# A change to a kernel

A Trainium2 kernel in raw Bass for eight cores. Each change is traced through the code before it is run; then its result is given, and at the end why.

## The inputs

From the reference program:

~~~python
D_MODEL = 1024
BATCH = 16
SEQ = 2048
DEPTH = 2
N_MIXERS = 2
N_HGRN_LAYERS = (DEPTH + N_MIXERS - 1) // N_MIXERS
N_CONV_LAYERS = DEPTH // N_MIXERS
MEM_LEN = 256
HGRN_HEADS = 8
HGRN_DIM = D_MODEL // HGRN_HEADS
HGRN_CHUNK = 64
CONV_WIDTH = 31
XATTN_HEADS = 4
XATTN_DIM = D_MODEL // XATTN_HEADS
D_FF = 2816
RMS_EPS = 1e-6
LN_EPS = 1e-5
kernel_name = "hgrn2_conformer_conv_interleaved_macaron_memxattn"
def setup_inputs(seed: int = 0) -> dict:
    key = jax.random.key(seed)
    ks = iter(jax.random.split(key, 40))
    D, F, L = D_MODEL, D_FF, DEPTH
    nA, nB = N_HGRN_LAYERS, N_CONV_LAYERS
    def w(shape, fan_in):
        return jax.random.normal(next(ks), shape, jnp.float32) * (fan_in ** -0.5)
    def gain(shape):
        return 1.0 + 0.02 * jax.random.normal(next(ks), shape, jnp.float32)
    def bias(shape):
        return 0.02 * jax.random.normal(next(ks), shape, jnp.float32)
    return {
        "x": jax.random.normal(next(ks), (BATCH, SEQ, D), jnp.float32),
        "mem": jax.random.normal(next(ks), (BATCH, MEM_LEN, D), jnp.float32),
        "ffn1_norm": gain((L, D)),
        "ffn1_w_in": w((L, D, 2 * F), D),
        "ffn1_w_out": w((L, F, D), F),
        "mix_norm": gain((L, D)),
        "hgrn_w_in": w((nA, D, 4 * D), D),
        "hgrn_head_norm": gain((nA, D)),
        "hgrn_w_out": w((nA, D, D), D),
        "hgrn_lb_logits": 0.1 * jax.random.normal(next(ks), (nA + 1, D), jnp.float32),
        "conv_w_in": w((nB, D, 2 * D), D),
        "conv_b_in": bias((nB, 2 * D)),
        "conv_dw": w((nB, CONV_WIDTH, D), CONV_WIDTH),
        "conv_dw_b": bias((nB, D)),
        "conv_ln_g": gain((nB, D)),
        "conv_ln_b": bias((nB, D)),
        "conv_w_out": w((nB, D, D), D),
        "conv_b_out": bias((nB, D)),
        "xattn_norm": gain((L, D)),
        "xattn_wq": w((L, D, D), D),
        "xattn_wkv": w((L, D, 2 * D), D),
        "xattn_wo": w((L, D, D), D),
        "ffn2_norm": gain((L, D)),
        "ffn2_w_in": w((L, D, 2 * F), D),
        "ffn2_w_out": w((L, F, D), F),
        "mem_norm": gain((D,)),
        "final_norm": gain((D,)),
    }
~~~

## The kernel

This version passes the check below. Parts that the changes do not touch are left out, as marked.

~~~python
import numpy as np
import concourse.bass as bass
import concourse.mybir as mybir
from concourse.bass_utils import run_bass_kernel_spmd
F32 = mybir.dt.float32
BF16 = mybir.dt.bfloat16
AF = mybir.ActivationFunctionType
ALU = mybir.AluOpType
D = 1024
KC = 8
FF = 2816
FC = 22
# ... lines 13 to 16 left out
RMS_EPS = 1e-6
# ... lines 18 to 22 left out
ENGS = ("pe", "act", "dve", "pool", "sp")
class Bank:
    __slots__ = ("vid", "i", "n", "lo")
    def __init__(self, vid, n, lo):
        self.vid = vid
        self.i = None
# ... lines 29 to 37 stand in the diff
    TBL_COST = 1300.0
    TBL_AGE = 6000.0
    TBL_LOOK = 1300.0
    def __init__(self):
        self.ops = []
# ... lines 43 to 46 left out
    def bank(self, n=1, lo=0):
# ... lines 48 to 50 left out
    def op(self, eng, fn, reads=(), writes=(), dma=False, d=None, nbytes=0, tbl=None, part=False, after=(), brk=False):
        idx = len(self.ops)
        deps = set(after)
        bank = None
        for k in reads:
            w = self.last_w.get(k)
            if w is not None:
                deps.add(w)
            if k[0] == "ps":
                bank = k[1]
                self.bank_ops.setdefault(bank, []).append(idx)
        for k in writes:
            w = self.last_w.get(k)
            if w is not None:
                deps.add(w)
            deps.update(self.readers.get(k, ()))
            if k[0] == "ps":
                bank = k[1]
# ... lines 69 to 77 stand in the diff
        for k in writes:
            self.last_w[k] = idx
            self.readers[k] = set()
        return idx
    def schedule(self):
        import heapq
        ops = self.ops
        node_of = [0] * len(ops)
        nodes = []
        cur_pe = None
        for i, o in enumerate(ops):
            if o["eng"] == "pe" and cur_pe is not None and o["bank"] == nodes[cur_pe]["bank"] and not o["brk"]:
                n = cur_pe
                nodes[n]["ops"].append(i)
            else:
                n = len(nodes)
                nodes.append(dict(eng=o["eng"], ops=[i], bank=o["bank"], pri=i, tbl=o["tbl"], load=None))
                if o["eng"] == "pe":
                    cur_pe = n
            node_of[i] = n
        for n in nodes:
            n["succ"] = []
            n["ndep"] = 0
            n["ready"] = 0.0
        for ni, n in enumerate(nodes):
            pred = {node_of[d] for i in n["ops"] for d in ops[i]["deps"]}
# ... lines 104 to 112 left out
        pe_nodes = [ni for ni, n in enumerate(nodes) if n["eng"] == "pe"]
        oldest = 0
        def holds(ni, b):
            stack = [x for x in bank_nodes[b] if x != ni and not nodes[x]["sched"]]
            seen = set(stack)
            while stack:
                x = stack.pop()
                if nodes[x]["eng"] == "pe":
                    return True
                for p in nodes[x]["pred"]:
                    if p != ni and p not in seen and not nodes[p]["sched"]:
                        seen.add(p)
# ... lines 125 to 129 left out
        ready = {e: [] for e in ENGS}
        future = {e: [] for e in ENGS}
        order = {e: [] for e in ENGS}
        for ni, n in enumerate(nodes):
            if n["ndep"] == 0:
                heapq.heappush(future[n["eng"]], (0.0, ni))
# ... lines 136 to 139 left out
        while left:
            best = None
            for e in ENGS:
                if ready[e]:
# ... lines 144 to 150 left out
            assert best is not None, "schedule: nothing is ready"
            t, e = best
            while future[e] and future[e][0][0] <= t:
                _, ni = heapq.heappop(future[e])
                heapq.heappush(ready[e], (nodes[ni]["pri"], ni))
# ... lines 156 to 159 left out
            if e == "act" and ready[e]:
                cand = sorted(ready[e])
                ok = [c for c in cand if nodes[c[1]]["tbl"] in (None, table)]
                first = cand[0]
                fit = ok[0] if ok else None
                if fit is not None and fit != first and t - nodes[first[1]]["ready"] > self.TBL_AGE:
                    fit = None
                if fit is None:
                    odd = next(c for c in cand if c not in ok)
                    soon = [c for c in future[e] if nodes[c[1]]["tbl"] == table and c[0] <= t + self.TBL_LOOK]
                    if soon and not ok and t - nodes[odd[1]]["ready"] <= self.TBL_AGE:
# ... lines 171 to 176 left out
                ready[e].remove(fit)
                heapq.heapify(ready[e])
                pick = fit[1]
            while ready[e] and pick is None:
                pri, ni = heapq.heappop(ready[e])
                n = nodes[ni]
                b = n["bank"]
                if e == "pe" and b is not None and b.i is None:
# ... lines 185 to 194 left out
                    if holds(ni, b):
# ... lines 196 to 200 left out
                        holders.add(b)
                    k = min(cand, key=lambda q: phys[q]["free"])
# ... lines 203 to 210 left out
            for h in held:
                heapq.heappush(ready[e], h)
            if pick is None:
                nxt = [phys[k]["free"] for k in range(self.NBANK) if phys[k]["busy"] is None and phys[k]["free"] > t]
                nxt += [future[x][0][0] for x in ENGS if future[x] and future[x][0][0] > t]
                nxt += [tfree[x] for x in ENGS if x != e and (ready[x] or future[x]) and tfree[x] > t]
# ... lines 217 to 221 left out
            dur = sum(ops[i]["d"] for i in n["ops"]) + switch
            end = tpick + dur
            tfree[e] = end
            if ops[n["ops"][0]]["dma"]:
                nb = ops[n["ops"][0]]["nbytes"]
                dma_free = max(dma_free, end) + nb / self.DMA_BW
                done = dma_free + self.DMA_LAT
            else:
                done = end + (self.PE_LAT if e == "pe" else self.XLAT)
            n["done"] = done
            n["sched"] = True
            n["start"] = tpick
            order[e].extend(n["ops"])
            left -= 1
            b = n["bank"]
            if b is not None:
                bank_left[b] -= 1
                if bank_left[b] == 0:
                    k = b.i
                    holders.discard(b)
                    for q in range(k, k + b.n):
                        phys[q]["busy"] = None
                        phys[q]["free"] = max(nodes[x]["done"] for x in bank_nodes[b])
                        phys[q]["prev"] = b
# ... lines 246 to 252 stand in the diff
            for q in prev:
                ops[nodes[ni]["ops"][0]]["deps"].update(self.bank_ops[q])
        for n in nodes:
            ops[n["ops"][0]]["load"] = n["load"]
        self.order = order
        self.span = max(n["done"] for n in nodes)
        self.nodes = nodes
        return order
    def emit(self, sems, dma_sems):
        ops = self.ops
        order = self.schedule()
        prev = None
        for i in order["pool"]:
            if not ops[i]["dma"]:
                if prev is not None and (ops[i]["part"] or ops[prev]["part"]):
                    ops[i]["deps"].add(prev)
# ... lines 269 to 273 left out
        for i, o in enumerate(ops):
            for d in o["deps"]:
                p = ops[d]
                if p["eng"] == o["eng"] and not p["dma"]:
                    assert pos[d] < pos[i]
                    if p["eng"] == "pe":
                        continue
                p["need"] = True
        for i, o in enumerate(ops):
            last = {}
            for d in o["deps"]:
                p = ops[d]
                if p["dma"]:
                    continue
                if p["eng"] == "pe" and o["eng"] == "pe":
                    continue
                e = p["eng"]
                if e not in last or pos[d] > pos[last[e]]:
                    last[e] = d
            o["ldeps"] = list(last.values()) + [d for d in o["deps"] if ops[d]["dma"]]
            for d in last.values():
                ops[d]["signal"] = True
# ... lines 296 to 298 left out
        slot_rr = {"sp": 0, "pool": 0}
        for e in ENGS:
            for i in order[e]:
                o = ops[i]
                if o["dma"]:
                    s = slot_rr[e] % half + (0 if e == "sp" else half)
# ... lines 305 to 307 left out
                    o["sem"] = ("dma", s)
                    o["val"] = slot_cnt[s]
                elif o["signal"]:
                    cnt[e] += 1
                    o["sem"] = ("eng", e)
# ... lines 313 to 316 left out
        def semobj(s):
            return dma_sems[s[1]] if s[0] == "dma" else sems[s[1]]
        def run(eng_name, eng):
            waited = {}
            for i in order[eng_name]:
                o = ops[i]
                if o.get("load"):
                    eng.preload_act_table_set(o["load"])
                need = {}
                for d in o["ldeps"]:
                    p = ops[d]
# ... lines 328 to 330 left out
                if o["dma"] and o["prev"] > 0:
# ... lines 332 to 334 left out
                for s, v in need.items():
                    if waited.get(s, 0) >= v:
                        continue
                    eng.wait_ge(semobj(s), v)
                    waited[s] = v
                ins = o["fn"](eng)
                if o["dma"]:
# ... lines 342 to 344 left out
            for i in order[eng_name]:
                o = ops[i]
                if o["dma"]:
                    s = o["sem"]
                    if waited.get(s, 0) < o["val"]:
                        eng.wait_ge(semobj(s), o["val"])
# ... lines 351 to 364 left out
    def keys(self, lo=0, hi=None):
        hi = self.n if hi is None else hi
        b0 = self.off + lo * self.esz
        b1 = self.off + hi * self.esz
        return [("pg", i) for i in range(b0 // PG, (b1 - 1) // PG + 1)]
# ... lines 370 to 384 left out
def build(T=2048, NSEQ=2, stages=None, dump=None):
# ... lines 386 to 392 left out
    x_d = din("x", [NSEQ, T, D])
    mem_d = din("mem", [NSEQ, MEM, D])
    ffn_norm_d = [din("ffn1_norm", [2, D]), din("ffn2_norm", [2, D])]
    ffn_win_d = [din("ffn1_w_in", [2, FC, 128, 2048]), din("ffn2_w_in", [2, FC, 128, 2048])]
    ffn_wout_d = [din("ffn1_w_out", [2, FC, 128, D]), din("ffn2_w_out", [2, FC, 128, D])]
    mix_norm_d = din("mix_norm", [2, D])
    hg_win_d = din("hgrn_w_in", [KC, 128, 4 * KC * 128])
    vec_d = din("vecs_in", [128, 64])
    hg_wout_d = din("hgrn_w_out", [1, D, D])
# ... lines 402 to 404 left out
    cv_bout_d = din("conv_b_out", [1, D])
    xa_norm_d = din("xattn_norm", [2, D])
# ... lines 407 to 409 left out
    mem_norm_d = din("mem_norm", [D])
    fin_norm_d = din("final_norm", [D])
    y_d = nc.dram_tensor("y", [NSEQ, T, D], F32, kind="ExternalOutput").ap()
# ... lines 413 to 417 left out
    with es:
        def sb(name, shape, dt):
            return es.enter_context(nc.sbuf_tensor(name, list(shape), dt))
        h = sb("h", [128, NT, D], F32)
        arena = sb("arena", [128, ARENA_B // 4], F32)
        gB = sb("gB", [128, 2, D], F32)
        hn_tok = sb("hn_tok", [128, 2, D], BF16)
        junk = sb("junk", [128, D], BF16)
        ident = sb("ident", [128, 128], BF16)
        ones = sb("ones", [128, 128], BF16)
        maskT = sb("maskT", [128, 128], BF16)
        stat = sb("stat", [128, 3, 32], F32)
# ... lines 430 to 433 left out
        mhalf = sb("mhalf", [128, 4], F32)
        ps = es.enter_context(nc.psum_tensor("ps", [128, 8, 512], F32))
# ... lines 436 to 438 left out
        P = Prog()
        CV = Carver(arena, ARENA_B)
# ... lines 441 to 446 left out
        memt_buf = ABuf(arena, ARENA_B - 8192, 2 * D, F32)
        memt = memt_buf.ap.rearrange("p (t d) -> p t d", d=D)
        V_L0, V_L1, V_HN, V_BA, V_BG, V_DWB, V_LNG, V_LNB, V_LB, V_NHO, V_MID, V_LHO = range(12)
        def psk(b):
            return [("ps", b)]
        def psb(b):
            return ps[:, b.i, :]
        def psb16(b):
            return ps[:, b.i, :].bitcast(BF16)
        def load_x_tile(sq, tt, after=()):
            return P.op("sp", lambda e: e.dma_start(out=h[:, tt, :], in_=x_d[sq, tt * 128:(tt + 1) * 128, :]), writes=[("h", tt)], dma=True, nbytes=1 << 19, after=after)
        P.op("pool", lambda e: e.memset(identf[:], 0.0), writes=identf_b.keys(), d=280)
        P.op("pool", lambda e: e.affine_select(out=identf[:], in_=identf[:], pattern=[[-1, 128]], compare_op=ALU.not_equal, fill=1.0, base=0, channel_multiplier=1), reads=identf_b.keys(), writes=identf_b.keys(), d=280)
        P.op("pool", lambda e: e.tensor_copy(out=ident[:], in_=identf[:]), reads=identf_b.keys(), writes=["ident"], d=280)
# ... lines 461 to 465 left out
        P.op("pool", lambda e: e.memset(mhalf[:], -0.5), writes=["mhalf"], d=100)
        def load_gain(slot, src, after=()):
            P.op("sp", lambda e: e.dma_start(out=gB[:, slot, :], in_=src.partition_broadcast(128)), writes=[("gB", slot)], dma=True, nbytes=1 << 19, after=after)
        gslot = [0]
        early = stages and stages[0] == "ffn1_0"
        x_at = [load_x_tile(0, 0)]
        if early:
            g_first = gslot[0] % 2
            gslot[0] += 1
# ... lines 475 to 484 stand in the diff
            load_gain(g, gain_src, after)
            return g
        def tile_rstd(tt):
            norm_stats(h[:, tt, :], tt, [("h", tt)])
            rstd_of(tt, 1, tt)
# ... lines 490 to 492 left out
        def norm_block(blk, g, skip_rstd=False):
            if not skip_rstd:
                block_rstd(blk)
            for tt in range(blk * 4, blk * 4 + 4):
                s = tt % 2
                P.op("dve", lambda e, tt=tt, s=s: e.scalar_tensor_tensor(out=hn_tok[:, s, :], in0=h[:, tt, :], scalar=stat[:, 2, tt:tt + 1], in1=gB[:, g, :], op0=ALU.mult, op1=ALU.mult),
                     reads=[("h", tt), ("rstd", tt), ("gB", g)], writes=[("hn_tok", s)], d=1280)
# ... lines 500 to 506 stand in the diff
                else:
                    fn = lambda e, tt=tt, b=b: e.tensor_copy(out=hnT[:, :, tt * 128:(tt + 1) * 128], in_=psb16(b).rearrange("p (c t) -> p c t", t=128))
                P.op(eng, fn, d=(1060 if eng == "act" else 700), reads=psk(b), writes=[k for c in range(KC) for k in hnT_buf.keys(c * T + tt * 128, c * T + (tt + 1) * 128)])
        fin_stage = [ABuf(arena, HNT_B + i * 4096, D, F32) for i in range(6)]
        def final_block(blk, g, sq_i):
            for tt in range(blk * 4, blk * 4 + 4):
                fs = fin_stage[tt % 3 + (3 if tt >= NT // 2 else 0)]
                tile_rstd(tt)
                P.op("dve", lambda e, tt=tt, fs=fs: e.scalar_tensor_tensor(out=fs.ap, in0=h[:, tt, :], scalar=stat[:, 2, tt:tt + 1], in1=gB[:, g, :], op0=ALU.mult, op1=ALU.mult),
                     reads=[("h", tt), ("rstd", tt), ("gB", g)], writes=fs.keys(), d=1280)
                P.op("sp", lambda e, tt=tt, fs=fs: e.dma_start(out=y_d[sq_i, tt * 128:(tt + 1) * 128, :], in_=fs.ap), reads=fs.keys(), writes=[("y", sq_i, tt)], dma=True, nbytes=1 << 19)
                if sq_i + 1 < NSEQ:
                    load_x_tile(sq_i + 1, tt)
        def hnT_keys(blk):
            if blk not in hk_cache:
                hk_cache[blk] = [k for c in range(KC) for k in hnT_buf.keys(c * T + blk * 512, c * T + (blk + 1) * 512)]
            return hk_cache[blk]
        hk_cache = {}
        def wload(dst_ap, src_ap, wkeys, after=()):
            return P.op("pool", lambda e: e.dma_start(out=dst_ap, in_=src_ap), writes=wkeys, dma=True, nbytes=int(np.prod(dst_ap.shape)) * 4, after=after)
        def add_to_h(tt, half, b):
            P.op("dve", lambda e: e.tensor_tensor(out=h[:, tt, half * 512:(half + 1) * 512], in0=psb(b), in1=h[:, tt, half * 512:(half + 1) * 512], op=ALU.add),
                 reads=psk(b) + [("h", tt)], writes=[("h", tt)])
        SUPERS = [4, 4, 2, 4, 4, 4]
        class Ffn:
            def __init__(self, which, layer, ends=(False, False)):
# ... lines 533 to 542 left out
                for j, (k, p) in enumerate(order):
                    c0 = sum(SUPERS[:k])
                    if j == 0 or order[j - 1][0] != k:
                        base = len(self.seq)
                        self.seq += range(c0, c0 + SUPERS[k])
# ... lines 548 to 551 left out
                self.wo = [CV.take(D, BF16) for _ in range(4)]
                self.act = [CV.take(2 * 512, BF16) for _ in range(6)]
                self.snap = [CV.take(512, F32) for _ in range(6)]
                self.sg = [CV.take(512, BF16) for _ in range(4)]
                self.up = [CV.take(512, BF16) for _ in range(2)]
# ... lines 557 to 574 left out
            def mix(self):
                c = self.mixed
                if c >= len(self.seq):
                    return
                self.mixed += 1
                u = self.wu[c % 4]
# ... lines 581 to 587 stand in the diff
            t0, t1 = 2 * p, 2 * p + 1
            tb = [(b.ap.rearrange("p (k n) -> p k n", n=512), b.keys()) for b in F.tb[p]]
            b11, b12, b21, b22 = x_half(0, t0), x_half(0, t1), x_half(1, t0), x_half(1, t1)
            for o, i0, i1 in ((tb[0], b12, b11), (b12, b22, b12), (tb[1], b22, tb[0]), (tb[2], b21, tb[1])):
                P.op("dve", lambda e, o=o, i0=i0, i1=i1: e.tensor_tensor(out=o[0], in0=i0[0], in1=i1[0], op=ALU.subtract), reads=i0[1] + i1[1], writes=o[1], d=1200)
        def emit_ffn(which, layer, hook, F=None):
# ... lines 594 to 598 left out
            def blk_mm(bank, ui, slot, x, start):
                u = F.wu[ui]
                for k in range(4):
                    P.op("pe", lambda e, bank=bank, k=k: e.matmul(psb(bank), lhsT=u.ap[:, slot * 512 + k * 128:slot * 512 + (k + 1) * 128], rhs=x[0][:, k, :], start=(start and k == 0), stop=(k == 3), skip_group_check=not start),
                         reads=u.keys(slot * 512, (slot + 1) * 512) + x[1], writes=psk(bank), brk=(k == 0))
            def snap(bank, s):
                P.op("act", lambda e: e.activation(out=s.ap, in_=psb(bank), func=AF.Copy), reads=psk(bank), writes=s.keys())
            def add(bank, s, o):
                P.op("dve", lambda e: e.tensor_tensor(out=o.ap, in0=psb(bank), in1=s.ap, op=ALU.add), reads=psk(bank) + s.keys(), writes=o.keys())
# ... lines 608 to 611 left out
            def make(i):
# ... lines 613 to 616 left out
                q.sg = [F.sg[(i % 2) * 2 + j] for j in range(2)]
                q.up = F.up[i % 2]
# ... lines 619 to 627 left out
            def period(q, m):
# ... lines 629 to 636 left out
                if m:
                    add(m.E, m.snap[2], m.up)
                if q:
                    prod(q, 2, q.B, True)
                    add(q.B, q.snap[0], q.snap[0])
                    silu(q.snap[0], q.sg[0])
                    prod(q, 6, q.A, False)
                    snap(q.A, q.snap[1])
                if m:
                    prod(m, 4, m.A, False)
                    P.op("dve", lambda e: e.tensor_tensor(out=m.act.ap[:, 0:512], in0=psb(m.A), in1=m.sg[0].ap, op=ALU.mult), reads=psk(m.A) + m.sg[0].keys(), writes=m.act.keys(0, 512))
# ... lines 648 to 654 stand in the diff
                bo = P.bank()
                n = len(members)
                for j, (c, act) in enumerate(members):
                    wo = F.wo[c % 4]
                    P.op("pe", lambda e, j=j, wo=wo, act=act: e.matmul(psb(bo), lhsT=act.ap[:, t8 * 128:(t8 + 1) * 128], rhs=wo.ap[:, half * 512:(half + 1) * 512], start=(j == 0), stop=(j == n - 1)),
                         reads=act.keys(t8 * 128, (t8 + 1) * 128) + wo.keys(half * 512, (half + 1) * 512), writes=psk(bo))
                P.op("dve", lambda e: e.scalar_tensor_tensor(out=h[:, tt, half * 512:(half + 1) * 512], in0=psb(bo), scalar=0.5, in1=h[:, tt, half * 512:(half + 1) * 512], op0=ALU.mult, op1=ALU.add),
                     reads=psk(bo) + [("h", tt)], writes=[("h", tt)])
# ... lines 663 to 687 left out
            for i in range(len(sets) + 1):
                q = make(i) if i < len(sets) else None
                if q is not None and q.p not in mixed_x:
                    mixed_x.add(q.p)
# ... lines 692 to 709 left out
        def emit_xattn(layer, hook):
# ... lines 711 to 715 left out
            wq = CV.take(KC * D, BF16)
            wo = CV.take(KC * D, BF16)
            kT = CV.take(KC * MEM, BF16)
            vsb = CV.take(2 * D, BF16)
# ... lines 720 to 722 left out
            rB = [CV.take(512, F32) for _ in range(2)]
# ... lines 724 to 726 left out
            vv = vsb.ap.rearrange("p (t n) -> p t n", n=D)
# ... lines 728 to 735 left out
            for i in range(4):
                wv = wkv[i % 2].ap.rearrange("p (k n) -> p k n", n=512)
                if i < 2:
                    for c4 in range(4):
                        b = P.bank()
                        for k in range(KC):
                            P.op("pe", lambda e, b=b, k=k, c4=c4, wv=wv: e.matmul(ps[:, b.i, 0:MEM], lhsT=wv[:, k, c4 * 128:(c4 + 1) * 128], rhs=memnT[:, k, :], start=(k == 0), stop=(k == KC - 1)),
                                 reads=wkv[i % 2].keys() + ["memnT"], writes=psk(b), d=110)
                        P.op("act", lambda e, b=b, c=i * 4 + c4: e.activation(out=kTv[:, c, :], in_=ps[:, b.i, 0:MEM], func=AF.Copy, scale=float(256 ** -0.5)), reads=psk(b), writes=kT.keys())
                else:
                    for mt in range(2):
                        b = P.bank()
                        for k in range(KC):
                            P.op("pe", lambda e, b=b, k=k, mt=mt, wv=wv: e.matmul(psb(b), lhsT=memnT[:, k, mt * 128:(mt + 1) * 128], rhs=wv[:, k, :], start=(k == 0), stop=(k == KC - 1)),
# ... lines 750 to 817 left out
        def emit_conv(hook):
# ... lines 819 to 825 left out
            WI = EX + 20480
# ... lines 827 to 836 left out
            wi = [at(WI + i * 4096, 2 * KC * 128, BF16) for i in range(2)]
            sb4 = [(q.ap, q.keys()) for q in [at(SB + i * 1024, 512, BF16) for i in range(3)]] + [(junk[:, 0:512], ["junk"])]
# ... lines 839 to 843 left out
            def pair(ap):
                return ap.rearrange("p (a n) -> p a n", n=256)
# ... lines 846 to 849 left out
            def u2v(c, blk):
# ... lines 851 to 853 left out
                return pair(q.ap), q.keys()
# ... lines 855 to 868 left out
            def bout_add(tt):
                P.op("pool", lambda e: e.tensor_tensor(out=h[:, tt, :], in0=h[:, tt, :], in1=gB[:, g, :], op=ALU.add), reads=[("h", tt), ("gB", g)], writes=[("h", tt)], d=2360)
            def load_wi(c):
                wload(wi[c % 2].ap, cv_win_d[c], wi[c % 2].keys())
            def exq(c, qd):
# ... lines 874 to 877 left out
                q = wi[0] if qd == 1 else ex[qd - 2]
# ... lines 879 to 886 left out
            for i in range(2):
                P.op("pool", lambda e, i=i: e.memset(uP[i].ap.rearrange("p (j b) -> p j b", b=RL)[:, :, 0:1], 0.0), writes=uP[i].keys() + [("upb", i, k) for k in range(NB)], d=130)
            def glu(c, blks):
                v = wi[c % 2].ap.rearrange("p (a k n) -> p a k n", a=2, n=128)
                upv = uP[c % 2].ap.rearrange("p (j b) -> p j b", b=RL)
                for blk in blks:
                    bg = P.bank()
                    ba = P.bank()
                    for (bb, a) in ((bg, 1), (ba, 0)):
                        for k in range(KC):
                            P.op("pe", lambda e, bb=bb, a=a, k=k, blk=blk: e.matmul(psb(bb), lhsT=v[:, a, k, :], rhs=hnT[:, k, blk * 512:(blk + 1) * 512], start=(k == 0), stop=(k == KC - 1)),
                                 reads=wi[c % 2].keys() + hnT_keys(blk), writes=psk(bb))
                    s = us[(c * NB + blk) % 3]
                    z = (c * NB + blk) % 2
                    P.op("act", lambda e, bg=bg, s=s: e.activation(out=s.ap, in_=psb(bg), func=AF.Sigmoid, bias=vecs[:, V_BG, c:c + 1]), reads=psk(bg) + [("vec", V_BG)], writes=s.keys(), tbl=SIGM, d=690)
                    P.op("dve", lambda e, ba=ba, s=s: e.scalar_tensor_tensor(out=s.ap, in0=psb(ba), scalar=vecs[:, V_BA, c:c + 1], in1=s.ap, op0=ALU.add, op1=ALU.mult),
# ... lines 903 to 909 stand in the diff
            def conv(c, blks):
                b = P.bank(n=4)
                up = uP[c % 2]
                lo, n = blks[0] * 16, len(blks) * 16
                for qd in range(4):
                    ea, ek = exq(c, qd)
                    ev = ea.rearrange("p (j w n) -> p j w n", w=2, n=128)
                    for jj in range(8):
                        j = qd * 8 + jj
                        for w in range(2):
                            pos = j * NBK % 512 + lo
                            cl[0] = P.op("pe", lambda e, jj=jj, j=j, w=w, ev=ev, pos=pos: e.matmul(ps[:, b.i + j * NBK // 512, pos:pos + n], lhsT=ev[:, jj, w, :], rhs=up.ap[:, j * RL + 1 - w + lo:j * RL + 1 - w + lo + n], start=(w == 0), stop=(w == 1)),
                                 reads=ek + up.keys() + [("upb", c % 2, k) for k in range(max(0, blks[0] - 1), blks[-1] + 1)], writes=psk(b), d=30, brk=(jj == 0 and w == 0), after=tuple(cl) if j + w == 0 and cl[0] else ())
# ... lines 923 to 926 left out
                def src():
                    return ps[:, b.i:b.i + 4, :].rearrange("p a n -> p (a n)")[:, 0:32 * NBK].rearrange("p (j b) -> p b j", b=NBK)
# ... lines 929 to 938 left out
                for i, (fn, bb) in enumerate(((AF.Identity, bs), (AF.Square, bq))):
                    for blk in blks:
                        o = sb4[(i * k + blk) % 4]
                        P.op("act", lambda e, blk=blk, fn=fn, o=o: e.activation(out=pair(o[0]), in_=u2v(c, blk)[0], func=fn, bias=vecs[:, V_DWB, c:c + 1]), reads=u2v(c, blk)[1] + [("vec", V_DWB)], writes=o[1], d=710)
                    for blk in blks:
                        o = sb4[(i * k + blk) % 4]
                        P.op("pe", lambda e, bb=bb, blk=blk, o=o: e.matmul(ps[32 * blk:32 * (blk + 1), bb.i, :], lhsT=ones[:, 0:32], rhs=o[0], start=(c == 0), stop=(c == KC - 1)),
# ... lines 946 to 954 left out
            def ln(hf):
                r0, r1 = 32 * HALF[hf][0], 32 * (HALF[hf][-1] + 1)
                (m, mk), (v, vk) = lnbuf(6, hf), lnbuf(7, hf)
                P.op("act", lambda e: e.activation(out=m[r0:r1, :], in_=ps[r0:r1, bs.i, :], func=AF.Copy, scale=1.0 / D), reads=psk(bs), writes=mk)
                P.op("dve", lambda e: e.tensor_tensor(out=v[r0:r1, :], in0=m[r0:r1, :], in1=m[r0:r1, :], op=ALU.mult), reads=mk, writes=vk, d=600)
                P.op("dve", lambda e: e.scalar_tensor_tensor(out=v[r0:r1, :], in0=ps[r0:r1, bq.i, :], scalar=1.0 / D, in1=v[r0:r1, :], op0=ALU.mult, op1=ALU.subtract), reads=psk(bq) + vk, writes=vk)
                P.op("act", lambda e: e.activation(out=v[r0:r1, :], in_=v[r0:r1, :], func=AF.Ln, bias=LN_EPS), reads=vk, writes=vk, tbl=LNEXP)
                P.op("act", lambda e: e.activation(out=v[r0:r1, :], in_=v[r0:r1, :], func=AF.Exp, scale=-0.5), reads=vk, writes=vk, tbl=LNEXP)
            def outp(blk):
# ... lines 964 to 966 left out
                br = P.bank()
                for sr, sk, bb in ((m, mk, bm), (v, vk, br)):
                    P.op("pe", lambda e, sr=sr, bb=bb: e.matmul(psb(bb), lhsT=avg32[rows, :].to_broadcast([32, 128]), rhs=sr[rows, :], start=True, stop=True), reads=sk + ["avg32"], writes=psk(bb), d=870)
                rB, rBk = hv(4, blk)
                P.op("act", lambda e: e.activation(out=rB, in_=pair(psb(br)), func=AF.Copy), reads=psk(br), writes=rBk)
                for c in range(KC):
                    n, nk = u2v(c, blk)
                    y, yk = yv(c, blk)
# ... lines 975 to 981 stand in the diff
                for half in range(2):
                    banks = [P.bank() for _ in range(4)]
                    steps = [(c, t4) for c in range(KC) for t4 in range(4)] if blk % HB == 0 else [(c, t4) for t4 in range(4) for c in range(KC)]
                    for c, t4 in steps:
                        y, yk = yv(c, blk)
                        w, wk = woutv[half][c // 4]
                        P.op("pe", lambda e, b=banks[t4], c=c, t4=t4, y=y, w=w: e.matmul(psb(b), lhsT=y[:, t4 * 128:(t4 + 1) * 128], rhs=w[:, c % 4 * 512:(c % 4 + 1) * 512], start=(c == 0), stop=(c == KC - 1)),
# ... lines 989 to 1016 left out
        def emit_hgrn(hook, mid=None):
            CV.reset()
            HG = 4
            wi = [CV.take(KC * 512, BF16) for _ in range(2)]
            wo = [CV.take(D, BF16) for _ in range(HG)]
            ogT = [[CV.take(512, BF16) for _ in range(NB)] for _ in range(HG)]
            SQ, TH, LF, G, W, rsB = [[CV.take(512, F32) for _ in range(2)] for _ in range(6)]
            gs, qg, kg, vt, scT, kgt, Sb, sqo = [[CV.take(512, BF16) for _ in range(2)] for _ in range(8)]
# ... lines 1025 to 1027 left out
            def load_head(hd):
                s = hd % 2
                v = wi[s].ap.rearrange("p (a k n) -> p a k n", a=4, n=128)
                for a in (1, 0, 3, 2):
                    wload(v[:, a], hg_win_d[hd][:, a * KC * 128:(a + 1) * KC * 128].rearrange("p (k n) -> p k n", n=128), wi[s].keys(a * KC * 128, (a + 1) * KC * 128))
            def load_wo(hd):
                wload(wo[hd % HG].ap, hg_wout_d[0][hd * 128:(hd + 1) * 128, :], wo[hd % HG].keys())
            def ch(buf):
                return buf.ap.rearrange("p (t n) -> p t n", n=128)
            def proj(i, hd, blk):
                u = i % 2
                s = hd % 2
                v = wi[s].ap.rearrange("p (a k n) -> p a k n", a=4, n=128)
                def grp(a):
                    bb = P.bank()
                    for k in range(KC):
                        P.op("pe", lambda e, bb=bb, a=a, k=k: e.matmul(psb(bb), lhsT=v[:, a, k, :], rhs=hnT[:, k, blk * 512:(blk + 1) * 512], start=(k == 0), stop=(k == KC - 1)),
                             reads=wi[s].keys(a * KC * 128, (a + 1) * KC * 128) + hnT_keys(blk), writes=psk(bb))
                    return bb
                bf = grp(1)
                P.op("act", lambda e: e.activation(out=TH[u].ap, in_=psb(bf), func=AF.Tanh, scale=-0.5), reads=psk(bf), writes=TH[u].keys(), tbl=SILU)
                bq = grp(0)
                P.op("act", lambda e: e.activation(out=SQ[u].ap, in_=psb(bq), func=AF.Silu), reads=psk(bq), writes=SQ[u].keys(), tbl=SILU)
                bgt = grp(3)
                P.op("act", lambda e: e.activation(out=gs[u].ap, in_=psb(bgt), func=AF.Silu), reads=psk(bgt), writes=gs[u].keys(), tbl=SILU)
                bv = P.bank()
# ... lines 1054 to 1060 stand in the diff
                P.op("act", lambda e: e.activation(out=LF[u].ap, in_=G[u].ap, func=AF.Exp), reads=G[u].keys(), writes=LF[u].keys(), tbl=LNEXP)
                P.op("act", lambda e: e.activation(out=G[u].ap, in_=G[u].ap, func=AF.Exp, scale=-1.0, bias=vecs[:, V_LHO, hd:hd + 1]), reads=G[u].keys() + [("vec", V_LHO)], writes=G[u].keys(), tbl=LNEXP, d=690)
                P.op("pool", lambda e: e.tensor_tensor(out=qg[u].ap, in0=SQ[u].ap, in1=LF[u].ap, op=ALU.mult), reads=SQ[u].keys() + LF[u].keys(), writes=qg[u].keys())
                P.op("dve", lambda e: e.scalar_tensor_tensor(out=kg[u].ap, in0=TH[u].ap, scalar=1.0, in1=G[u].ap, op0=ALU.add, op1=ALU.mult), reads=TH[u].keys() + G[u].keys(), writes=kg[u].keys(), d=820)
                P.op("pool", lambda e: e.tensor_copy(out=egl[:, i % 4, :], in_=LF[u].ap[:, 127::128]), reads=LF[u].keys(), writes=[("egl", i % 4)], d=200)
            def rec(i, hd, blk):
                u = i % 2
# ... lines 1068 to 1084 stand in the diff
                        P.op("dve", lambda e, c=c, cs=cs: e.tensor_copy(out=ch(W[u])[:, c, :], in_=ps[:, bds.i, cs]), reads=psk(bds), writes=W[u].keys(0, 128), d=290)
                        continue
                    pw, pc, pe_ = (W[1 - u], 3, (i - 1) % 4) if c == 0 else (W[u], c - 1, i % 4)
                    P.op("dve", lambda e, c=c, cs=cs, pw=pw, pc=pc, pe_=pe_: e.scalar_tensor_tensor(out=ch(W[u])[:, c, :], in0=ch(pw)[:, pc, :], scalar=egl[:, pe_, pc:pc + 1], in1=ps[:, bds.i, cs], op0=ALU.mult, op1=ALU.add),
                         reads=psk(bds) + pw.keys(pc * 128, (pc + 1) * 128) + [("egl", pe_)], writes=W[u].keys(c * 128, (c + 1) * 128), d=350)
                P.op("pool", lambda e: e.tensor_tensor(out=ch(Sb[u]), in0=ch(W[u]), in1=egl[:, i % 4, :, None].to_broadcast([128, 4, 128]), op=ALU.mult), reads=W[u].keys() + [("egl", i % 4)], writes=Sb[u].keys())
                bo = P.bank()
# ... lines 1092 to 1102 stand in the diff
                P.op("act", lambda e: e.activation(out=rsB[u].ap, in_=psb(bs), func=AF.Ln, bias=RMS_EPS, scale=1.0 / 128), reads=psk(bs), writes=rsB[u].keys(), tbl=LNEXP, d=690)
                P.op("act", lambda e: e.activation(out=rsB[u].ap, in_=rsB[u].ap, func=AF.Exp, scale=-0.5), reads=rsB[u].keys(), writes=rsB[u].keys(), tbl=LNEXP)
                P.op("dve", lambda e: e.scalar_tensor_tensor(out=rsB[u].ap, in0=psb(bo), scalar=vecs[:, V_HN, hd:hd + 1], in1=rsB[u].ap, op0=ALU.mult, op1=ALU.mult), reads=psk(bo) + rsB[u].keys() + [("vec", V_HN)], writes=rsB[u].keys(), d=710)
                ot = ogT[hd % HG][blk]
                P.op("pool", lambda e: e.tensor_tensor(out=ot.ap, in0=rsB[u].ap, in1=gs[u].ap, op=ALU.mult), reads=rsB[u].keys() + gs[u].keys(), writes=ot.keys())
            def outp(hd, blk):
                for t4 in range(4):
                    tt = blk * 4 + t4
                    for half in range(2):
                        b = P.bank()
                        for q in range(HG):
                            P.op("pe", lambda e, b=b, t4=t4, half=half, q=q: e.matmul(psb(b), lhsT=ogT[q][blk].ap[:, t4 * 128:(t4 + 1) * 128], rhs=wo[q].ap[:, half * 512:(half + 1) * 512], start=(q == 0), stop=(q == HG - 1)),
# ... lines 1115 to 1137 left out
        def emit_mem(sq_i):
            g = gslot[0] % 2
            load_gain(g, mem_norm_d)
            P.op("sp", lambda e: e.dma_start(out=memt[:], in_=mem_d[sq_i].rearrange("(t p) d -> p t d", p=128)), writes=memt_buf.keys(), dma=True, nbytes=1 << 20)
            for mt in range(2):
                norm_stats(memt[:, mt, :], 16 + mt, memt_buf.keys())
            rstd_of(16, 2, "m")
            for mt in range(2):
                s = mt % 2
                P.op("dve", lambda e, mt=mt, s=s: e.scalar_tensor_tensor(out=hn_tok[:, s, :], in0=memt[:, mt, :], scalar=stat[:, 2, 16 + mt:17 + mt], in1=gB[:, g, :], op0=ALU.mult, op1=ALU.mult),
                     reads=memt_buf.keys() + [("rstd", "m"), ("gB", g)], writes=[("hn_tok", s)], d=1280)
# ... lines 1149 to 1155 stand in the diff
        if early:
            first_ffn = Ffn(0, 0, (True, False))
            w0 = first_ffn.load((x_at[2],))
            w1 = first_ffn.load((x_at[5],))
            w2 = first_ffn.load((x_at[7],))
# ... lines 1161 to 1165 left out
        P.op("sp", lambda e: e.dma_start(out=vecs[:, 0:8, :], in_=vec_d.rearrange("p (v c) -> p v c", c=8)), writes=[("vec", v) for v in range(8)], dma=True, nbytes=1 << 15, after=(w2,) if early else ())
        P.op("dve", lambda e: e.tensor_tensor(out=vecs[:, V_LB, :], in0=vecs[:, V_L0, :], in1=vecs[:, V_L1, :], op=ALU.subtract), reads=[("vec", V_L0), ("vec", V_L1)], writes=[("vec", V_LB)])
        P.op("act", lambda e: e.activation(out=vecs[:, V_LB, :], in_=vecs[:, V_LB, :], func=AF.Sigmoid), reads=[("vec", V_LB)], writes=[("vec", V_LB)], tbl=SIGM)
        P.op("dve", lambda e: e.tensor_scalar(out=vecs[:, V_NHO, :], in0=vecs[:, V_LB, :], scalar1=0.5, scalar2=-0.5, op0=ALU.mult, op1=ALU.add), reads=[("vec", V_LB)], writes=[("vec", V_NHO)], d=100)
        P.op("dve", lambda e: e.tensor_scalar(out=vecs[:, V_MID, :], in0=vecs[:, V_LB, :], scalar1=0.5, scalar2=0.5, op0=ALU.mult, op1=ALU.add), reads=[("vec", V_LB)], writes=[("vec", V_MID)], d=100)
        P.op("act", lambda e: e.activation(out=vecs[:, V_LHO, :], in_=vecs[:, V_NHO, :], func=AF.Ln, scale=-1.0), reads=[("vec", V_NHO)], writes=[("vec", V_LHO)], tbl=LNEXP, d=200)
        for sq_i in range(NSEQ):
# ... lines 1173 to 1186 left out
            def store_block(blk, sq_i=sq_i):
                for tt in range(blk * 4, blk * 4 + 4):
                    P.op("sp", lambda e, tt=tt: e.dma_start(out=y_d[sq_i, tt * 128:(tt + 1) * 128, :], in_=h[:, tt, :]), reads=[("h", tt)], writes=[("y", sq_i, tt)], dma=True)
# ... lines 1190 to 1200 left out
            else:
# ... lines 1202 to 1204 left out
                for i, (gsrc, emit_fn) in enumerate(seq_stages):
                    if i + 1 < len(seq_stages):
# ... lines 1207 to 1210 left out
                        def hk_pre(blk, pre_done=pre_done):
                            block_rstd(blk)
                            pre_done.add(blk)
# ... lines 1214 to 1219 left out
        def _(e):
            run("sp", e)
# ... lines 1222 to 1236 left out
def conv_toeplitz(dw):
    pad = np.concatenate([dw, np.zeros((1, D), dw.dtype)], axis=0)
# ... lines 1239 to 1270 left out
def kernel(**inputs):
    arrs = host_inputs(inputs)
    B, T, _ = arrs["x"].shape
# ... lines 1274 to 1283 left out
~~~

## The check

Each version is built for the chip and then run in the instruction-level simulator with its race detector on. The run must end, and the outputs must be finite and agree with the reference within bounds. A version can fail by a data race, a semaphore race, a deadlock, NaN or inf, wrong values, a read of memory that it has not written, or a refusal by the build. The simulator fills memory that was never written with NaN and refuses most reads of bytes that still belong to an earlier tile.

## Change 1, to the kernel above

~~~diff
--- before.py
+++ after.py
@@ -29,9 +29,10 @@
         self.n = n
         self.lo = lo
 class Prog:
-    XLAT = 200.0
+    XLAT = 195.0
+    OVERLAP = 95.0
     PE_LAT = 260.0
-    DMA_LAT = 2200.0
+    DMA_LAT = 1600.0
     DMA_BW = 285.0
     NBANK = 8
     MAX_HOLD = 4
@@ -69,9 +70,11 @@
                 self.bank_ops.setdefault(bank, []).append(idx)
         deps.discard(idx)
         if d is None:
-            d = {"pe": 216.0, "act": 600.0, "dve": 710.0, "pool": 1270.0, "sp": 60.0}[eng]
+            d = {"pe": 216.0, "act": 597.0, "dve": 690.0, "pool": 1270.0, "sp": 60.0}[eng]
             if dma and eng == "pool":
-                d = 950.0
+                d = 550.0
+        if eng == "act" or eng == "dve":
+            d -= self.OVERLAP
         self.ops.append(dict(eng=eng, fn=fn, deps=deps, dma=dma, signal=False, d=d, bank=bank, nbytes=nbytes, tbl=tbl, part=part, brk=brk))
         for k in reads:
             self.readers.setdefault(k, set()).add(idx)
@@ -246,7 +249,7 @@
             for s in n["succ"]:
                 m = nodes[s]
                 m["ndep"] -= 1
-                m["ready"] = max(m["ready"], done if m["eng"] != e or ops[n["ops"][0]]["dma"] else (end if e == "pe" else done - 100.0))
+                m["ready"] = max(m["ready"], done if m["eng"] != e or ops[n["ops"][0]]["dma"] else (end if e == "pe" else done))
                 if m["ndep"] == 0:
                     heapq.heappush(future[m["eng"]], (m["ready"], s))
         for ni, prev in self.extra.items():
@@ -475,10 +478,10 @@
             load_gain(g_first, ffn_norm_d[0][0])
         x_at += [load_x_tile(0, tt) for tt in range(1, min(8, NT))]
         def norm_stats(src_tile_ap, col, rkeys):
-            P.op("act", lambda e: e.activation(out=junk[:], in_=src_tile_ap, func=AF.Square, accum_out=stat[:, 0, col:col + 1]), reads=rkeys, writes=[("ss", col), "junk"], d=1250)
+            P.op("act", lambda e: e.activation(out=junk[:], in_=src_tile_ap, func=AF.Square, accum_out=stat[:, 0, col:col + 1]), reads=rkeys, writes=[("ss", col), "junk"], d=1235)
         def rstd_of(c0, n, key):
-            P.op("pool", lambda e: e.tensor_scalar(out=stat[:, 1, c0:c0 + n], in0=stat[:, 0, c0:c0 + n], scalar1=1.0 / D, scalar2=RMS_EPS, op0=ALU.mult, op1=ALU.add), reads=[("ss", c) for c in range(c0, c0 + n)], writes=[("sd", key)], d=200)
-            P.op("pool", lambda e: e.tensor_tensor(out=stat[:, 2, c0:c0 + n], in0=stat[:, 1, c0:c0 + n], in1=mhalf[:, 0:n], op=ALU.pow), reads=[("sd", key), "mhalf"], writes=[("rstd", key)], d=800)
+            P.op("pool", lambda e: e.tensor_scalar(out=stat[:, 1, c0:c0 + n], in0=stat[:, 0, c0:c0 + n], scalar1=1.0 / D, scalar2=RMS_EPS, op0=ALU.mult, op1=ALU.add), reads=[("ss", c) for c in range(c0, c0 + n)], writes=[("sd", key)], d=280)
+            P.op("pool", lambda e: e.tensor_tensor(out=stat[:, 2, c0:c0 + n], in0=stat[:, 1, c0:c0 + n], in1=mhalf[:, 0:n], op=ALU.pow), reads=[("sd", key), "mhalf"], writes=[("rstd", key)], d=640)
         def begin_norm(gain_src, after=()):
             g = gslot[0] % 2
             gslot[0] += 1
@@ -500,7 +503,7 @@
                 b = P.bank()
                 for c in range(KC):
                     P.op("pe", lambda e, c=c, s=s, b=b: e.transpose(out=psb16(b)[:, c * 128:(c + 1) * 128], in_=hn_tok[:, s, c * 128:(c + 1) * 128], identity=ident[:]),
-                         reads=[("hn_tok", s), "ident"], writes=psk(b), d=61)
+                         reads=[("hn_tok", s), "ident"], writes=psk(b), d=56)
                 eng = "act" if tt % 2 == 0 else "dve"
                 if eng == "act":
                     fn = lambda e, tt=tt, b=b: e.activation(out=hnT[:, :, tt * 128:(tt + 1) * 128], in_=psb16(b).rearrange("p (c t) -> p c t", t=128), func=AF.Copy)
@@ -581,7 +584,7 @@
                 def q(i):
                     return u.ap[:, i * 512:(i + 1) * 512], u.keys(i * 512, (i + 1) * 512)
                 for o, i0, i1, op in ((4, 3, 2, ALU.add), (5, 4, 0, ALU.subtract), (3, 0, 3, ALU.subtract), (6, 1, 5, ALU.subtract)):
-                    P.op("dve", lambda e, o=o, i0=i0, i1=i1, op=op: e.tensor_tensor(out=q(o)[0], in0=q(i0)[0], in1=q(i1)[0], op=op), reads=q(i0)[1] + q(i1)[1], writes=q(o)[1], d=350)
+                    P.op("dve", lambda e, o=o, i0=i0, i1=i1, op=op: e.tensor_tensor(out=q(o)[0], in0=q(i0)[0], in1=q(i1)[0], op=op), reads=q(i0)[1] + q(i1)[1], writes=q(o)[1], d=425)
         def x_half(kh, blk):
             return hnT[:, kh * 4:(kh + 1) * 4, blk * 512:(blk + 1) * 512], [k for c in range(kh * 4, kh * 4 + 4) for k in hnT_buf.keys(c * T + blk * 512, c * T + (blk + 1) * 512)]
         def mix_x(F, p):
@@ -648,7 +651,7 @@
                     prod(m, 3, m.E, False)
                     add(m.E, m.snap[1], m.snap[1])
                     silu(m.snap[1], m.sg[1])
-                    P.op("dve", lambda e: e.tensor_tensor(out=m.act.ap[:, 512:1024], in0=m.up.ap, in1=m.sg[1].ap, op=ALU.mult), reads=m.up.keys() + m.sg[1].keys(), writes=m.act.keys(512, 1024), d=350)
+                    P.op("dve", lambda e: e.tensor_tensor(out=m.act.ap[:, 512:1024], in0=m.up.ap, in1=m.sg[1].ap, op=ALU.mult), reads=m.up.keys() + m.sg[1].keys(), writes=m.act.keys(512, 1024), d=425)
             def outtile(grp, t8, half):
                 p, members = grp
                 tt = p * 8 + t8
@@ -903,7 +906,7 @@
                          reads=psk(ba) + s.keys() + [("vec", V_BA)], writes=s.keys(), d=750)
                     P.op("dve", lambda e, s=s, z=z: e.transpose(out=hn_tok[:, z, 0:512], in_=s.ap), reads=s.keys(), writes=[("hn_tok", z)], d=710)
                     P.op("act", lambda e, blk=blk, z=z: e.activation(out=upv[:, :, 1 + blk * 16:1 + (blk + 1) * 16], in_=hn_tok[:, z, 0:512].rearrange("p (b n) -> p n b", n=32), func=AF.Copy),
-                         reads=[("hn_tok", z)], writes=[("upb", c % 2, blk)], d=720)
+                         reads=[("hn_tok", z)], writes=[("upb", c % 2, blk)], d=1060)
             bs = P.bank(lo=4)
             bq = P.bank(lo=4)
             cl = [None]
@@ -975,7 +978,7 @@
                     P.op("dve", lambda e, c=c, n=n: e.scalar_tensor_tensor(out=n, in0=n, scalar=vecs[:, V_DWB, c:c + 1], in1=pair(psb(bm)), op0=ALU.add, op1=ALU.subtract),
                          reads=nk + psk(bm) + [("vec", V_DWB)], writes=nk, d=750)
                     if blk % HB == 0 and c % 2 == 0:
-                        P.op("dve", lambda e, n=n: e.tensor_tensor(out=n, in0=n, in1=rB, op=ALU.mult), reads=nk + rBk, writes=nk, d=700)
+                        P.op("dve", lambda e, n=n: e.tensor_tensor(out=n, in0=n, in1=pair(psb(br)), op=ALU.mult), reads=nk + psk(br) + rBk, writes=nk, d=710)
                     else:
                         P.op("pool", lambda e, n=n: e.tensor_tensor(out=n, in0=n, in1=rB, op=ALU.mult), reads=nk + rBk, writes=nk, d=1300)
                     P.op("act", lambda e, c=c, n=n, y=y: e.activation(out=pair(y), in_=n, func=AF.Silu, scale=vecs[:, V_LNG, c:c + 1], bias=vecs[:, V_LNB, c:c + 1]), reads=nk + [("vec", V_LNG), ("vec", V_LNB)], writes=nk + yk, tbl=SILU, d=800)
@@ -1054,7 +1057,7 @@
                 for t4 in range(4):
                     for k in range(KC):
                         P.op("pe", lambda e, t4=t4, k=k: e.matmul(ps[:, bv.i, t4 * 128:(t4 + 1) * 128], lhsT=hnT[:, k, blk * 512 + t4 * 128:blk * 512 + (t4 + 1) * 128], rhs=v[:, 2, k, :], start=(k == 0), stop=(k == KC - 1)),
-                             reads=wi[s].keys(2 * KC * 128, 3 * KC * 128) + hnT_keys(blk), writes=psk(bv), d=61)
+                             reads=wi[s].keys(2 * KC * 128, 3 * KC * 128) + hnT_keys(blk), writes=psk(bv), d=56)
                 P.op("dve", lambda e: e.tensor_copy(out=vt[u].ap, in_=psb(bv)), reads=psk(bv), writes=vt[u].keys())
                 P.op("act", lambda e: e.activation(out=LF[u].ap, in_=TH[u].ap, func=AF.Ln, scale=vecs[:, V_NHO, hd:hd + 1], bias=vecs[:, V_MID, hd:hd + 1]), reads=TH[u].keys() + [("vec", V_NHO), ("vec", V_MID)], writes=LF[u].keys(), tbl=LNEXP, d=800)
                 P.op("dve", lambda e: e.tensor_tensor_scan(out=G[u].ap, data0=rmask.ap, data1=LF[u].ap, initial=0.0, op0=ALU.mult, op1=ALU.add), reads=LF[u].keys() + rmask.keys(), writes=G[u].keys(), d=1260)
@@ -1068,17 +1071,17 @@
                 bkt = P.bank()
                 for c in range(4):
                     cs = slice(c * 128, (c + 1) * 128)
-                    P.op("pe", lambda e, cs=cs: e.transpose(out=psb16(bkt)[:, cs], in_=kg[u].ap[:, cs], identity=ident[:]), reads=kg[u].keys() + ["ident"], writes=psk(bkt), d=61)
+                    P.op("pe", lambda e, cs=cs: e.transpose(out=psb16(bkt)[:, cs], in_=kg[u].ap[:, cs], identity=ident[:]), reads=kg[u].keys() + ["ident"], writes=psk(bkt), d=56)
                 P.op("act", lambda e: e.activation(out=kgt[u].ap, in_=psb16(bkt)[:, 0:512], func=AF.Copy), reads=psk(bkt), writes=kgt[u].keys())
                 bsc = P.bank()
                 for c in range(4):
                     cs = slice(c * 128, (c + 1) * 128)
-                    P.op("pe", lambda e, cs=cs: e.matmul(ps[:, bsc.i, cs], lhsT=kg[u].ap[:, cs], rhs=qg[u].ap[:, cs], start=True, stop=True), reads=kg[u].keys() + qg[u].keys(), writes=psk(bsc), d=61)
+                    P.op("pe", lambda e, cs=cs: e.matmul(ps[:, bsc.i, cs], lhsT=kg[u].ap[:, cs], rhs=qg[u].ap[:, cs], start=True, stop=True), reads=kg[u].keys() + qg[u].keys(), writes=psk(bsc), d=56)
                 P.op("dve", lambda e: e.tensor_tensor(out=ch(scT[u]), in0=ps[:, bsc.i, :].rearrange("p (t n) -> p t n", n=128), in1=maskT[:, None, :].to_broadcast([128, 4, 128]), op=ALU.mult), reads=psk(bsc) + ["maskT"], writes=scT[u].keys())
                 bds = P.bank()
                 for c in range(4):
                     cs = slice(c * 128, (c + 1) * 128)
-                    P.op("pe", lambda e, c=c, cs=cs: e.matmul(ps[:, bds.i, cs], lhsT=kgt[u].ap[:, cs], rhs=ch(vt[u])[:, c, :], start=True, stop=True), reads=kgt[u].keys() + vt[u].keys(), writes=psk(bds), d=61)
+                    P.op("pe", lambda e, c=c, cs=cs: e.matmul(ps[:, bds.i, cs], lhsT=kgt[u].ap[:, cs], rhs=ch(vt[u])[:, c, :], start=True, stop=True), reads=kgt[u].keys() + vt[u].keys(), writes=psk(bds), d=56)
                 for c in range(4):
                     cs = slice(c * 128, (c + 1) * 128)
                     if blk == 0 and c == 0:
@@ -1092,11 +1095,11 @@
                 for c in range(4):
                     cs = slice(c * 128, (c + 1) * 128)
                     first = blk == 0 and c == 0
-                    P.op("pe", lambda e, c=c, cs=cs, first=first: e.matmul(ps[:, bo.i, cs], lhsT=ch(vt[u])[:, c, :], rhs=scT[u].ap[:, cs], start=True, stop=first), reads=vt[u].keys() + scT[u].keys(), writes=psk(bo), d=61)
+                    P.op("pe", lambda e, c=c, cs=cs, first=first: e.matmul(ps[:, bo.i, cs], lhsT=ch(vt[u])[:, c, :], rhs=scT[u].ap[:, cs], start=True, stop=first), reads=vt[u].keys() + scT[u].keys(), writes=psk(bo), d=56)
                     if first:
                         continue
                     sp_, sc_ = (Sb[1 - u], 3) if c == 0 else (Sb[u], c - 1)
-                    P.op("pe", lambda e, cs=cs, sp_=sp_, sc_=sc_: e.matmul(ps[:, bo.i, cs], lhsT=ch(sp_)[:, sc_, :], rhs=qg[u].ap[:, cs], start=False, stop=True), reads=sp_.keys() + qg[u].keys(), writes=psk(bo), d=61)
+                    P.op("pe", lambda e, cs=cs, sp_=sp_, sc_=sc_: e.matmul(ps[:, bo.i, cs], lhsT=ch(sp_)[:, sc_, :], rhs=qg[u].ap[:, cs], start=False, stop=True), reads=sp_.keys() + qg[u].keys(), writes=psk(bo), d=56)
                 P.op("act", lambda e: e.activation(out=sqo[u].ap, in_=psb(bo), func=AF.Square), reads=psk(bo), writes=sqo[u].keys())
                 bs = P.bank()
                 P.op("pe", lambda e: e.matmul(psb(bs), lhsT=ones[:], rhs=sqo[u].ap, start=True, stop=True), reads=sqo[u].keys() + ["ones"], writes=psk(bs))
@@ -1149,7 +1152,7 @@
                 b = P.bank()
                 for c in range(KC):
                     P.op("pe", lambda e, c=c, s=s, b=b: e.transpose(out=psb16(b)[:, c * 128:(c + 1) * 128], in_=hn_tok[:, s, c * 128:(c + 1) * 128], identity=ident[:]),
-                         reads=[("hn_tok", s), "ident"], writes=psk(b), d=61)
+                         reads=[("hn_tok", s), "ident"], writes=psk(b), d=56)
                 P.op("dve", lambda e, mt=mt, b=b: e.tensor_copy(out=memnT[:, :, mt * 128:(mt + 1) * 128], in_=psb16(b).rearrange("p (c t) -> p c t", t=128)), reads=psk(b), writes=["memnT"])
         first_ffn = None
         w0 = 0
~~~

### Trace

1. The diff, hunk by hunk.
- Hunk 1: `XLAT` 200 to 195, new `OVERLAP = 95.0`, `DMA_LAT` 2200 to 1600; cost constants only.
- Hunk 2: default `d` for act, dve and pool DMAs changes; `d -= self.OVERLAP` for act and dve.
- Hunk 3: the modelled `ready` time of a same-engine successor becomes `done` instead of `done - 100.0`.
- Hunk 4: `d=` in `norm_stats` and `rstd_of`.
- Hunk 5: `d=` 61 to 56 on the `norm_block` transposes.
- Hunks 6 to 8: `d=` in `mix`, in `period`, and on the `upv` copy in `glu`.
- Hunk 9: conv `outp`, DVE branch: `in1=rB` (SBUF) becomes `in1=pair(psb(br))` (PSUM bank `br`); `reads` gains `psk(br)` and keeps `rBk`.
- Hunks 10 to 13: `d=` 61 to 56 on PE ops of `proj`, `rec` and `emit_mem`.

2. Do the cost changes reach any semaphore directly? `d`, `XLAT`, `DMA_LAT` and `ready` feed `dur`, `done`, `tfree` and the heaps, which fix `order` and the physical bank `b.i`. `emit` builds waits from `o["deps"]`: `last[e]` holds the latest dependency per engine by `pos`, and `ldeps` adds every DMA dependency. A node enters `future` only under `if m["ndep"] == 0`, so every new order is still topological over the declared edges. The smallest printed `d` on act or dve is `d=100` (the `V_NHO` op); 100 − 95 = 5 stays positive, so `end` does not precede `tpick`. The edges between ops come from keys, not from times.

3. Can a new order expose an undeclared hazard? The printed ops declare what they touch: `junk` is keyed "junk" both in `norm_stats` and in `sb4`; `hn_tok` is keyed by slot in `norm_block`, `glu` and `emit_mem`; `stat` columns 16 and 17 for memory tiles lie apart from tile columns 0 to 15 (T/128 = 16 tiles). One coarse spot: the W copy for `blk == 0 and c == 0` declares `W[u].keys(0, 128)`, exactly chunk 0. Same-engine act, dve and pool edges also get semaphores, since only `pe`→`pe` is skipped by `continue`. Bank reuse is covered by `deps.update(self.bank_ops[q])` for the previous holder, recomputed for whichever assignment the new times give. Most of the candidate choice (lines 185 to 194, 196 to 200 and 203 to 210) is left out. No undeclared access appears in the printed lines.

4. DMA slots under a new order: `s = slot_rr[e] % half + ...` walks `order[e]`, and `run` adds a wait when `o["prev"] > 0`, so a slot's earlier DMA is awaited before reuse, whatever the order. The values are counted after scheduling, in `order`, so they follow the new order.

5. Hunk 9, operands. The op is `tensor_tensor(out=n, in0=n, in1=pair(psb(br)), op=mult)` on DVE. `n` comes from `u2v(c, blk)`, an arena buffer, so SBUF, [128, 2, 256]. `pair(psb(br))` is 512 fp32 split by `n=256`, also [128, 2, 256]. The Trainium skill, "PSUM — Partial Sum Buffer", allows VectorE one tensor input from PSUM; here only `in1` is PSUM, and the output is SBUF. The pool branch keeps `rB`, so GpSimd gets no PSUM operand. The operand is legal.

6. Who writes `br` before this read? The matmul `psb(bb)` for `(v, vk, br)` with `start=True, stop=True` writes all 128 partitions × 512 columns (`to_broadcast([32, 128])` gives M = 128). `writes=psk(br)` makes it `last_w`, and the new `reads` list picks it up as a dependency. Values: `rB` was `Copy` of `pair(psb(br))`, so the DVE now reads the same numbers, at equal or higher precision. No change beyond rounding.

7. Bank collision with the ACT copy? ACT reads bank `br` once: `activation(out=rB, in_=pair(psb(br)))`, `writes=rBk`. The DVE ops now read the same bank. The same page warns that even two readers on different engines collide in one bank and quadrant. Read-read edges are not generated by `psk` alone, because `reads` only adds `last_w`. But `reads=nk + psk(br) + rBk` keeps `rBk`, whose `last_w` is the ACT copy; the DVE therefore waits on the ACT semaphore, which is attached to the returned instruction. With `blk % HB == 0`, c = 0, 2, 4, 6 each carry that edge; c = 1, 3, 5, 7 go to pool and never touch `br`. After the copy no other engine reads `br`, so only DVE reads follow. The retained `rBk` closes the collision.

8. Bank lifetime. Each new read appends its index to `self.bank_ops[br]`, and the op touches a single bank, so `bank = k[1]` is `br`, as the preceding op's is `bm`. `bank_left[br]` now counts the matmul, the ACT copy and four DVE nodes; `br` is released only after c = 6 is scheduled, and the next holder's first op depends on all of `bank_ops[br]`, DVE reads included. A later `start=True` matmul into that physical bank cannot overtake them. How `bank_nodes` is built (lines 104 to 112) is left out; nodes carry `bank=o["bank"]`.

9. Bank count and a scheduling stall. During `outp` for such a block: `bm`, `br`, `bs` and `bq` (live until the second `ln`), and the four output banks of one half make 8 = `NBANK`. Suppose the four output banks are taken first while `br` is still held. The DVE ops on `br` need `n` after the `bm` subtraction, the ACT copy and the PE matmuls on `bm` and `br`; an output matmul needs `y` of c = 0, which already depends on both, so both are allocated before any output bank. The remaining readers of `br` are DVE ops with no further bank request, so `br` drains alongside `bm`, whose last reader is c = 7, later in program order than c = 6. `br` thus lives about as long as `bm` does. Does `holds` or `MAX_HOLD = 4` change? When `br` is picked, `holds` walks unscheduled predecessors of its other nodes; these now include the `bm` subtraction and possibly the `bm` matmul, which is issued earlier (`(m, mk, bm)` first) and normally scheduled already. If `br` counted as a holder, it is one more of four; the limit logic in lines 196 to 200 is left out.

10. DVE neighbours. The new op sits behind the in-place `scalar_tensor_tensor` on `n`; `nk` gives a same-engine edge that is signalled and awaited. It now has one SBUF tensor input, so it is no two-SBUF-input instruction of the hang rule. The following `Silu` on ACT reads `nk` and waits on DVE as before. No SBUF or semaphore is added.

11. Weighing. Nothing certain fails. The possible faults are a latent race opened by the new order in left-out code, and a scheduler stall over banks; neither is shown by the printed lines. The riskiest new access is the DVE read of bank `br` beside the ACT read, closed by `rBk` in `reads=nk + psk(br) + rBk`, with reuse closed by `deps.update(self.bank_ops[q])`. The forecast is a pass.

Verdict before the run: it passes the check (chance of passing: 88 in 100).

### Result

The version passed the check. It also gave the right result on a Trainium2 chip.

## Why change 1 passed

A near version failed with a data race:

~~~text
PsumBankConflict: PSUM bank conflict (core 0): DVE READ(ps) and the earlier Activation READ(ps) both use PSUM bank 1, partitions 0-31, and nothing orders them: the earlier instruction is Activation instruction #1349 and engine DVE is only synchronized with Activation instructions through #1348.
Prior Instruction I-3397 : ACT Activation out=[dt.float32@arena_set+4096:[[31744, 128], [1024, 2], [1, 256]]] in=[dt.float32@ps_set+512:[[4096, 128], [1, 512]], 0, 1, 0] func=ActivationFunctionType.Copy  update:S[s_act]++1
[cut]
~~~

From that version to this one:

~~~diff
--- before.py
+++ after.py
@@ -979,5 +979,5 @@
                          reads=nk + psk(bm) + [("vec", V_DWB)], writes=nk, d=750)
                     if blk % HB == 0 and c % 2 == 0:
-                        P.op("dve", lambda e, n=n: e.tensor_tensor(out=n, in0=n, in1=pair(psb(br)), op=ALU.mult), reads=nk + psk(br), writes=nk, d=710)
+                        P.op("dve", lambda e, n=n: e.tensor_tensor(out=n, in0=n, in1=pair(psb(br)), op=ALU.mult), reads=nk + psk(br) + rBk, writes=nk, d=710)
                     else:
                         P.op("pool", lambda e, n=n: e.tensor_tensor(out=n, in0=n, in1=rB, op=ALU.mult), reads=nk + rBk, writes=nk, d=1300)
~~~

Almost all of the change is cost constants, which move the order and the bank assignment but not the edges that come from keys. The one new access is the DVE multiply in `outp` reading `pair(psb(br))` from PSUM, the bank that ACT also reads in `activation(out=rB, in_=pair(psb(br)), func=AF.Copy)`.

Two rules meet here. From the code: in `op`, a key in `reads` adds only `self.last_w.get(k)`, so two readers of `psk(br)` each wait on the matmul and not on each other. From the Trainium skill, "PSUM — Partial Sum Buffer": two engines in one bank and quadrant collide, reads against reads included. The message applies the same rule.

The near version declares `reads=nk + psk(br)`. Its message names a DVE read and an earlier Activation `Copy` of a [128, 512] PSUM source in bank 1, with DVE synchronized through #1348 while the copy is #1349. The copy's output in two runs of 256 fits `rB`; the DVE side is cut, likely the c = 0 multiply.

Keeping `rBk` in `reads` makes the copy, last writer of `rBk`, a dependency, so DVE waits for its semaphore. The earlier kernel had the same copy, but its DVE op read `rB` in SBUF, with `rBk` declared, and ACT was the only reader of `br`.

The trace in hindsight. Step 7 decided it: it named the ACT and DVE reads of `br`, saw that `psk` gives no read-read edge, and closed it with `rBk`, the hazard of the near version's message. The last sentence of step 2 is too broad: the bank-reuse edges of `deps.update(self.bank_ops[q])` follow the bank assignment, which the modelled times give, as step 3 says. Steps 3, 8 and 9 rested on left-out lines (bank candidate choice, `bank_nodes`, the `MAX_HOLD` logic); step 9 also guessed that the `bm` matmul is "normally scheduled already". Step 4 leaned on the partly left-out `prev` wait. The run settles the two open doubts for this schedule: no stall over banks, and no race reported under the new order.

To carry over. When an operand moves from an SBUF copy to the PSUM bank it was copied from, list every engine that reads that bank. If the dependency tracker orders reads only after writes, check that some key still orders the new reader after the other engine's read.
